# A change to a kernel

A Trainium2 kernel in Tile. Each change is traced through the code before it is run; then its result is given, and at the end why.

## The inputs

From the reference program:

~~~python
D_MODEL = 1024
BATCH = 1
SEQ = 256
DEPTH = 1
N_META = 16
BLOCK = 128
PAD_FRONT = BLOCK - N_META
HEAD_DIM = 64
FOX_HEADS = 8
SWA_Q_HEADS = 8
SWA_KV_HEADS = 2
WINDOW = 128
N_BUCKETS = 32
MAX_DISTANCE = 128
D_FF = 2816
EPS = 1e-6
NEG = -1e30
FORGET_BIAS_INIT = 2.0
FOX_W = FOX_HEADS * HEAD_DIM
SWA_QW = SWA_Q_HEADS * HEAD_DIM
SWA_KVW = SWA_KV_HEADS * HEAD_DIM
D_IN = 3 * FOX_W + FOX_HEADS + SWA_QW + 2 * SWA_KVW + 2 * D_MODEL
DEPTH_2 = 2
N_MIXERS = 2
N_A = (DEPTH_2 + 1) // 2
N_B = DEPTH_2 // 2
CHUNK = 128
A_WIDTH = D_MODEL
A_GROUPS = 8
A_GROUP_DIM = A_WIDTH // A_GROUPS
N_HEADS = 8
HEAD_DIM_2 = D_MODEL // N_HEADS // 2
V_HEAD_DIM = 2 * HEAD_DIM_2
QK_WIDTH = N_HEADS * 2 * HEAD_DIM_2
V_WIDTH = N_HEADS * V_HEAD_DIM
Q_BLOCK = 128
ROT_DIM = HEAD_DIM_2 // 4
ROPE_THETA = 500000.0
D_FF_2 = 4 * D_MODEL
PLE_DIM = 256
MAX_POS_OFFSET = 4096
RMS_EPS = 1e-6
LN_EPS = 1e-5
SUBLN_EPS = 1e-5
_drawn_inputs = setup_inputs
def setup_inputs(seed=0):
    out = dict(first_inputs(seed))
    for name, value in second_inputs(seed + 1).items():
        if name != "x":
            out[name + "_2"] = value
    return out
def setup_inputs(seed=0):
    import zlib
    import numpy as np
    out = dict(_drawn_inputs(seed))
    spreads = {}
    factors = {'forget_bias': 28.88,
     'fox_q_norm': 3.124,
     'fox_k_norm': 3.106,
     'swa_q_norm': 5.824,
     'swa_k_norm': 6.53,
     'swa_sinks': 8.0,
     'g_ple_pre_2': 4.957,
     'a_ln_g_2': 3.549,
     'a_ln_b_2': 7.77,
     'b_lam_q1_2': 8.0,
     'b_lam_k1_2': 4.471,
     'b_lam_q2_2': 8.0,
     'b_subln_g_2': 2.701,
     'ple_b_gate_2': 25.636}
    for name, (base, spread) in spreads.items():
        noise = np.random.default_rng([zlib.crc32(name.encode()), seed]).standard_normal(out[name].shape)
        drawn = base * np.exp(spread * noise) if base else spread * noise
        out[name] = __import__('jax').numpy.asarray(drawn.astype(out[name].dtype))
    for name, factor in factors.items():
        out[name] = (out[name] * factor).astype(out[name].dtype)
    return out
~~~

## The kernel

This version passes the check below. Parts that the changes do not touch are left out, as marked.

~~~python
import math
from collections import deque
from contextlib import ExitStack
import numpy as np
import concourse.bass as bass
import concourse.tile as tile
from concourse import mybir
from concourse._compat import with_exitstack
F32 = mybir.dt.float32
F32R = mybir.dt.float32r
I32 = mybir.dt.int32
ACT = mybir.ActivationFunctionType
ALU = mybir.AluOpType
PSUM = bass.MemoryType.PSUM
D = 1024
KD = 8
T = 272
M0 = 16
S = 256
# ... lines 20 to 25 stand in the diff
OH0 = 271
OH1 = 383
OHL = OH0 + OH1
TOK3 = [(0, 128), (128, 128), (256, 16)]
TOK2 = [(0, 128), (128, 128)]
PC = {}
def _pcols():
    n = 0
    for name in ["ffn1_norm", "mix_norm", "ffn2_norm"]:
        PC[name] = n
        n += 8
    for name in ["g_mix_pre", "g_mix_post", "g_ffn_pre", "g_ffn_post", "g_ple_pre", "g_ple_post", "ple_b_gate"]:
        for i in range(2):
            PC[name, i] = n
            n += 8
    for name in ["fox_q_norm", "fox_k_norm", "swa_q_norm", "swa_k_norm", "forget_bias", "subln_g"]:
        PC[name] = n
        n += 1
    for name, w in [("swa_sinks", 8), ("lam_q", 2), ("lam_k", 2), ("w_fa", 64)]:
        PC[name] = n
        n += w
    PC["end"] = n
_pcols()
CC = {"ident": 0, "ones": 128, "bones": 256, "mask": 258, "tril": 530, "invf": 658, "sgn": 659, "end": 660}
def _constants():
    c = np.zeros((128, CC["end"]), np.float32)
# ... lines 52 to 81 left out
def kernel_body(ctx, tc, hT_in, w_in_all, par_in, cst_in, oh_in, tab_in, pT_in, pos_in,
                           ln_in, wsT_in, out, plan, upto=99):
    nc = tc.nc
    PEe, V, A, G = nc.tensor, nc.vector, nc.scalar, nc.gpsimd
    perm = ctx.enter_context(tc.tile_pool(name="perm", bufs=1))
# ... lines 87 to 107 left out
    def prep_hi(u, n=1, dst=None):
        if u < n_units:
            h = dst if dst is not None else whl_p.tile([128, 1024], F32R, name="wh", tag="wh", bufs=LOOK + 3)
            for c in parts(n):
                A.activation(out=h[:, c], in_=stage[u][:, c], func=ACT.Copy)
            whi[u] = h
    def prep_lo(u, n=1, dst=None):
        if u < n_units:
            l = dst if dst is not None else whl_p.tile([128, 1024], F32R, name="wl", tag="wl", bufs=LOOK + 2)
# ... lines 117 to 133 left out
    side = []
    def start(gen):
        s = [0, gen, False]
        side.append(s)
        return s
    def step(s):
        try:
            s[0] = next(s[1])
            if s[0] is None:
                s[0] = 1
        except StopIteration:
            s[2] = True
            side.remove(s)
    def pump():
        for s in list(side):
# ... lines 149 to 151 left out
    def drain(s=None):
        if s is None:
            while side:
                for x in list(side):
                    if not x[2]:
                        step(x)
        else:
            while not s[2]:
                step(s)
# ... lines 161 to 177 left out
    def gemm(name, groups, K, rhs, ncol, evac, spare=0, extra=(), keep=1):
        held, out, nb = [], [], 0
        extra = dict(extra)
        def take(g, ps):
            stages = [evac(m, ps[i][:, 0:ncol]) or [] for i, m in enumerate(g)]
            for j in range(max(len(x) for x in stages) - keep):
                for x in stages:
                    if j < len(x) - keep:
                        x[j]()
            for f in held:
                f()
            held[:] = [x[j] for j in range(-keep, 0) for x in stages if x]
            if len(g) > 1:
                while held:
                    held.pop(0)()
        late = spare > 0
        for n, g in enumerate(groups):
            ps = []
            for i in range(len(g)):
                if i >= 4 or (len(g) == 1 and spare):
                    spare -= len(g) == 1
                    ps.append(aux("o"))
                else:
                    ps.append(mmps())
            for k in range(K):
                xh, xl = rhs(k)
                for i, m in enumerate(g):
                    if extra.get(nb) == "calm":
                        st["look"] = 1
                    elif nb in extra:
                        ahead(extra[nb])
                    nb += 1
                    wh, wl = block(name, k, m)
                    mm3(ps[i][:, 0:ncol], wh, wl, xh, xl, k == 0, k == K - 1)
            out.append((g, ps))
            if n or not late:
                for o in out:
                    take(*o)
                out = []
        for f in held:
            f()
# ... lines 219 to 235 left out
    load(0, FIRST)
    nc.sync.dma_start(out=hT[:, 1:4], in_=hv[:, 1:4])
    load(1)
    nc.sync.dma_start(out=hT[:, 4:6], in_=hv[:, 4:6])
    load(2)
    nc.sync.dma_start(out=hT[:, 6:8], in_=hv[:, 6:8])
    for u in range(3, NST):
        load(u)
    nc.sync.dma_start(out=cst, in_=cst_in)
    ident = C("ident", 128)
    ones = C("ones", 128)
    nhalf = perm.tile([128, 32], F32, name="nhalf")
    G.memset(nhalf, -0.5)
    scrap = perm.tile([128, 1], F32, name="scrap")
    def split_x(src, gcol, hi, lo):
        A.activation(out=hi, in_=src, func=ACT.Copy, scale=gcol)
        V.scalar_tensor_tensor(out=lo, in0=src, scalar=gcol, in1=hi.bitcast(F32), op0=ALU.mult, op1=ALU.subtract)
    def split_hi(src, hi):
        A.activation(out=hi, in_=src, func=ACT.Copy)
    def split_lo(src, hi, lo):
        V.tensor_tensor(out=lo, in0=src, in1=hi.bitcast(F32), op=ALU.subtract)
    def split(src, hi, lo):
        split_hi(src, hi)
        split_lo(src, hi, lo)
    def split_xh(src, gcol, hi):
        A.activation(out=hi, in_=src, func=ACT.Copy, scale=gcol)
# ... lines 262 to 268 stand in the diff
        def square(self, src, s=None):
            s = s if s is not None else tt([128, self.ncol], "acc" if self.n == 0 else "sq", bufs=2 if self.n == 0 else 4)
            A.activation(out=s, in_=src, func=ACT.Square)
            if self.n == 0:
                self.acc = s
            self.s.append(s)
            self.n += 1
        def accum(self, i):
            if 0 < i < KD - self.sep:
                V.tensor_tensor(out=self.acc, in0=self.acc, in1=self.s[i], op=ALU.add)
        def later(self):
            for i in range(1, KD - self.sep):
                self.accum(i)
                yield 2
        def add(self, src):
            self.square(src)
            self.accum(self.n - 1)
    res = {}
    def norm_gen(sq, ncol, eps, waits, copy=True):
        toks = TOK3 if ncol == T else TOK2
        if waits[0]:
            yield waits[0]
        sa, sb = aux("t"), aux("s")
        one = sq.sep == 0
        st = [sa[:, 0:1], sa[:, 1:2] if one else sb[:, 0:1], sb[:, 1:2]]
        def stat(b, src, first, last):
# ... lines 295 to 297 left out
        for x in parts[:-1]:
            stat(0, x, x is parts[0], False)
            stat(1, x, x is parts[0], False)
        if waits[1]:
            yield waits[1]
# ... lines 303 to 305 left out
        if ncol == T:
            for x in parts:
                stat(2, x, x is parts[0], x is parts[-1])
# ... lines 309 to 311 left out
        G.tensor_tensor(out=r[:, 0:2], in0=r[:, 0:2], in1=nhalf[:, 0:2], op=ALU.pow)
        if ncol == T:
            G.tensor_tensor(out=r[0:16, 2:3], in0=r[0:16, 2:3], in1=nhalf[0:16, 0:1], op=ALU.pow)
        res["r"] = r
        if waits[2]:
            yield waits[2]
# ... lines 318 to 321 left out
        if copy:
            R = tt([128, T], "R")
            A.activation(out=R[:, 0:ncol], in_=rp[:, 0:ncol], func=ACT.Copy)
# ... lines 325 to 328 left out
    def xr(c0, ncol):
        h, l = xt["h"], xt["l"]
        return lambda k: (h[:, k, c0:c0 + ncol], l[:, k, c0:c0 + ncol])
    def resid(c0, gnext, sq):
        def f(m, ps):
            h = hT[:, m, c0:]
            hi, lo, g = xt["h"][:, m, c0:], xt["l"][:, m, c0:], P(gnext, m)
# ... lines 336 to 344 left out
    def finish(c0=M0):
        for k in range(KD):
            nc.sync.dma_start(out=out[k * 128:(k + 1) * 128, :], in_=hT[:, k, c0:c0 + S])
    sch = ctx.enter_context(tc.manual_schedule())
    touch(ACT.Silu)
# ... lines 350 to 372 left out
    def first_squares():
        for k in range(KD - SQ0, KD):
            square_x(k)
            yield 1
    start(first_squares())
    def swiglu(tag, ncol, sq, gnext, after):
# ... lines 379 to 384 left out
        def evac(m, ps):
            drain(rg)
# ... lines 387 to 389 left out
            if m < FF:
                pend[m] = t
                return [lambda: A.activation(out=t, in_=t, func=ACT.Silu), lambda: None]
# ... lines 393 to 397 left out
        touch(ACT.Silu)
        gemm(tag + "_w_in", [[0, FF, 1, FF + 1]] + [[m] for j in range(2, FF) for m in (j, FF + j)],
             KD, xr(c0, ncol), ncol, evac, 2)
# ... lines 401 to 403 left out
        gemm(tag + "_w_out", [[m] for m in range(KD)], FF,
             lambda k: (ah[k // per][:, k % per], al[k // per][:, k % per]), ncol, resid(c0, gnext, sq2))
# ... lines 406 to 408 left out
    def bias_vectors():
# ... lines 410 to 416 left out
        yield 24
        e = big.tile([8, OHL], F32, name="eb", tag="ep")
        for c0, n in ((0, OH0), (OH0, OH1)):
            ps = aux("t")
            PEe.matmul(ps[0:8, 0:n], lhsT=tab, rhs=oh[:, c0:c0 + n], start=True, stop=True)
            A.activation(out=e[:, c0:c0 + n], in_=ps[0:8, 0:n], func=ACT.Copy)
            yield 3
# ... lines 424 to 427 left out
        yield 3
        le = tt([128, 2], "le", bufs=1)
        A.activation(out=le, in_=ps[:, 0:2], func=ACT.Exp)
        yield 8
# ... lines 432 to 438 left out
    if upto == 1:
        return finish()
# ... lines 441 to 451 left out
    def mixer(sq, gnext):
        rg = start(norm_gen(sq, T, EPS, WAITS['mix']))
        x = xr(0, T)
        xs = xr(M0, S)
        s0 = big.tile([128, 1744], F32, name="s0", tag="slot0")
        kn = s0[:, 0:1088].rearrange("p (k t) -> p k t", k=4)
        kbn = s0[:, 1088:1360]
        vbn = s0[:, 1360:1744].rearrange("p (k t) -> p k t", k=3)
        qn = slot(1, [128, 4, T], F32, "qn")
        vn = slot(2, [128, 3, 512], F32, "vn")
        gate = [slot(3, [128, 8, S], F32, "ga"), slot(4, [128, 8, S], F32, "gb")]
        of = slot(5, [128, 2, 4, S], F32R, "of")
        osw = slot(6, [128, 2, 4, S], F32R, "osw")
        sb = [slot(7, [128, 4, 416], F32, "sb"), big.tile([128, 4, 416], F32, name="sbf", tag="f")]
        qbn = big.tile([128, 4, T], F32, name="qbn", tag="ep")
        hnk = big.tile([16, 4, T], F32R, name="hnk", tag="pT")
        nck = hnk[0:8, 2:4]
        def evac_R(ps, out):
            V.tensor_tensor(out=out, in0=ps, in1=res["R"][:, T - ps.shape[1]:], op=ALU.mult)
        class HeadNorm:
            def __init__(self):
                self.dst, self.g, self.sp = [], [], None
            def add(self, ps, dst, gcol):
                drain(rg)
                evac_R(ps, dst)
                s = ta([128, T], "hsq")
                A.activation(out=s, in_=dst, func=ACT.Square)
                self.dst.append(dst)
# ... lines 480 to 486 stand in the diff
                    o = self.rows * b + 2 * i
                    PEe.matmul(self.sp[0:n, o:o + 2], lhsT=s[:, c0:c0 + n], rhs=C("bones", 2), start=True, stop=True)
            def gen(self):
                r = self.rows
                m = tt([128, 48], "hm", bufs=1)
                for n, o, c in ((128, 0, 2 * r), (16, 2 * r, r)):
# ... lines 493 to 499 stand in the diff
                hh = hnk[:, 0:2]
                split(ph[0:r, 0:T], hh[0:r, 0], hh[0:r, 1])
                yield 4
                for i, (dst, g) in enumerate(zip(self.dst, self.g)):
                    pb = aux("o")
                    e = sel[0:r, 128 * i:128 * i + 128]
                    PEe.matmul(pb[:, 0:T], lhsT=e, rhs=hh[0:r, 0], start=True, stop=False)
# ... lines 507 to 512 stand in the diff
        gemm("wk", [[0, 1, 2, 3]], KD, x, T, lambda m, ps: pend.append(hn.add(ps, kn[:, m], P("fox_k_norm"))))
        gemm("wq", [[m] for m in range(4)], KD, x, T, lambda m, ps: pend.append(hn.add(ps, qn[:, m], gq[:, 0:1])))
        for j in range(2):
            d, o = sb[j], ebr.offset + 4 * j * OHL
            for dst, off, step, n in ((d[:, :, 0:144], 127, 8 * OHL - 1, 144), (d[:, :, 144:160], 0, 8 * OHL, 16),
                                      (d[:, :, 160:416], OH0 + 127, 8 * OHL - 1, 256)):
                nc.sync.dma_start(out=dst, in_=bass.AP(ebr.tensor, o + off, [[step, 128], [OHL, 4], [1, n]]))
        pf = mmps()
        for k in range(KD):
            xh, xl = x(k)
            mm3(pf[0:8, 0:T], wfa[:, 0, 8 * k:8 * k + 8], wfa[:, 1, 8 * k:8 * k + 8], xh, xl, k == 0, k == KD - 1)
        for g in pend:
            drain(g)
        hg = start(hn.gen())
        def forget():
            z = ta([8, T], "fz")
            V.tensor_tensor(out=z, in0=pf[0:8, 0:T], in1=res["R"][0:8, :], op=ALU.mult)
# ... lines 530 to 547 stand in the diff
        pend = []
        gemm("wqb", [[m] for m in range(4)], KD, x, T, lambda m, ps: pend.append(hn2.add(ps, qbn[:, m], gq[:, 1:2])))
        gemm("wkb", [[0]], KD, x, T, lambda m, ps: pend.append(hn2.add(ps, kbn, P("swa_k_norm"))))
        def v_gen(raw, dst, c0):
            yield 3
            pv = aux("t")
            for b, (t0, n) in enumerate(TOK3):
                PEe.transpose(pv[0:n, 128 * b:128 * b + 128], raw[:, t0:t0 + n], ident)
            A.activation(out=dst[:, 0:2, c0:c0 + 128], in_=pv[:, 0:256].rearrange("p (b c) -> p b c", b=2), func=ACT.Copy)
            A.activation(out=dst[0:16, 2, c0:c0 + 128], in_=pv[0:16, 256:384], func=ACT.Copy)
        def evac_v(dst):
            def f(m, ps):
                raw = big.tile([128, T], F32, name="raw", tag="sin" if m % 2 else "cos")
                evac_R(ps, raw)
                start(v_gen(raw, dst, 128 * m))
            return f
        gemm("wvb", [[0]], KD, x, T, evac_v(vbn))
        for g in pend:
            drain(g)
# ... lines 567 to 573 stand in the diff
            heads.append((h, r, qn[r, h // 2], kn[r, h // 2], vn[:, :, 64 * h:64 * h + 64], None, of, h // 2, h % 2))
        for t in range(4):
            for j in range(2):
                r = slice(64 * j, 64 * j + 64)
                heads.append((t + 4 * j, r, qbn[r, t], kbn[r, :], vbn[:, :, 64 * j:64 * j + 64],
                              sb[j][:, t], osw, t, j))
        hs = {}
        def at_a(i):
            h, r, q, k, v, bias, o, t, j = heads[i]
            if bias is None:
                pb = mmps()
                e8 = idr[0:8, h:h + 1].to_broadcast([8, 128])
                PEe.matmul(pb[:, 0:T], lhsT=e8, rhs=nck[:, 0], start=True, stop=False)
                PEe.matmul(pb[:, 0:T], lhsT=e8, rhs=nck[:, 1], start=False, stop=True)
                fb = ta([128, 416], "fb")
                V.tensor_tensor(out=fb[:, 0:144], in0=pb[:, 0:144], in1=C("mask", 272)[:, 128:272], op=ALU.add)
                V.tensor_tensor(out=fb[:, 144:416], in0=pb[:, 0:272], in1=C("mask", 272), op=ALU.add)
            else:
                fb = bias
            sc = aux("s")
            PEe.matmul(sc[:, 0:144], lhsT=q[:, 16:144], rhs=k[:, 0:144], start=True, stop=True)
            PEe.matmul(sc[:, 144:416], lhsT=q[:, 144:272], rhs=k, start=True, stop=True)
            n = ta([128, 418], "ns")
            p = ta([128, 418], "pr")
            mx = tt([128, 8], "mx")
            w = 0 if bias is None else 1
# ... lines 600 to 602 left out
            for b, (o0, s0_, l) in enumerate(((0, 0, 144), (145, 144, 272))):
                V.tensor_tensor_reduce(out=n[:, o0:o0 + l], in0=sc[:, s0_:s0_ + l], in1=fb[:, s0_:s0_ + l], scale=-1.0,
                                       scalar=nsink[:, h:h + 1] if w else 3e38, op0=ALU.add, op1=ALU.min,
                                       accum_out=mx[:, b:b + 1])
                A.activation(out=p[:, o0:o0 + l + w], in_=n[:, o0:o0 + l + w], func=ACT.Exp, scale=-1.0,
                             bias=mx[:, b:b + 1], accum_out=mx[:, 2 + b:3 + b])
            hs[i] = (p, mx)
        def at_b(i):
            p, mx = hs[i]
# ... lines 612 to 615 left out
            hs[i] = p
        def at_c(i):
            j = heads[i][8]
            p = hs[i]
            if j == 0:
                hs["o"] = aux("o")
            po = hs["o"]
            pt = aux("t")
            PEe.transpose(pt[:, 0:128], p[:, 0:128], ident)
            PEe.transpose(pt[:, 128:256], p[:, 145:273], ident)
            PEe.transpose(pt[:, 256:384], p[:, 273:401], ident)
            PEe.transpose(po[0:16, 256:384], p[:, 128:144], ident)
            PEe.transpose(po[0:16, 384:512], p[:, 401:417], ident)
            t = big.tile([128, 384], F32, name="pt", tag="pt" if i % 2 else "praw")
            tc_ = tt([16, 256], "ptc")
            A.activation(out=t, in_=pt[:, 0:384], func=ACT.Copy)
            A.activation(out=tc_, in_=po[0:16, 256:512], func=ACT.Copy)
            hs[i] = (t, tc_, po)
        def at_e(i):
            h, r, q, k, v, bias, o, t, j = heads[i]
            pt, pc, po = hs.pop(i)
            o0, o1 = po[r, 0:128], po[r, 128:256]
            PEe.matmul(o0, lhsT=v[:, 0], rhs=pt[:, 0:128], start=True, stop=False)
            PEe.matmul(o0, lhsT=v[0:16, 1], rhs=pc[:, 0:128], start=False, stop=True)
            PEe.matmul(o1, lhsT=v[:, 0], rhs=pt[:, 128:256], start=True, stop=False)
            PEe.matmul(o1, lhsT=v[:, 1], rhs=pt[:, 256:384], start=False, stop=False)
            PEe.matmul(o1, lhsT=v[0:16, 2], rhs=pc[:, 128:256], start=False, stop=True)
# ... lines 643 to 661 stand in the diff
                t = tt([128, T], "t")[:, 0:S]
                evac_R(ps, t)
                A.activation(out=gate[g][:, m], in_=t, func=ACT.Tanh, scale=0.5)
            return f
        gemm("wga", [[m] for m in range(KD)], KD, xs, S, evac_gate(0))
        gemm("wgb", [[m] for m in range(KD)], KD, xs, S, evac_gate(1))
        yh = slot(0, [128, KD, S], F32R, "yh")
        yl = slot(1, [128, KD, S], F32R, "yl")
        yf = slot(2, [128, KD, S], F32, "yf")
        def evac_f(m, ps):
            V.scalar_tensor_tensor(out=yf[:, m], in0=gate[0][:, m], scalar=1.0, in1=ps, op0=ALU.add, op1=ALU.mult)
        def evac_s(m, ps):
            t = ta([128, T], "t")[:, 0:S]
            V.scalar_tensor_tensor(out=t, in0=gate[1][:, m], scalar=1.0, in1=ps, op0=ALU.add, op1=ALU.mult)
            V.tensor_tensor(out=t, in0=t, in1=yf[:, m], op=ALU.add)
            return [lambda: split_hi(t, yh[:, m]), lambda: split_lo(t, yh[:, m], yl[:, m])]
        singles = [[m] for m in range(KD)]
        gemm("wbf", singles, 4, lambda k: (of[:, 0, k], of[:, 1, k]), S, evac_f)
        drain()
        gemm("wbs", singles, 4, lambda k: (osw[:, 0, k], osw[:, 1, k]), S, evac_s)
        new_x()
        sq2 = Sq(S, 0)
        gemm("w_out", [[0, 1, 2, 3], [4], [5], [6], [7]], KD, lambda k: (yh[:, k], yl[:, k]), S, resid(M0, gnext, sq2))
        return sq2
    sq = mixer(sq, "ffn2_norm")
    if upto == 2:
        return finish()
    late = {}
    def late_loads():
        w = big.tile([128, 2, KD, 128], F32, name="wsb", tag="slot3")
# ... lines 692 to 701 left out
    if upto == 3:
        return finish()
    FIRST4 = [[0, 1, 2, 3]] + [[m] for m in range(4, KD)]
    hs_ = hT[:, :, M0:]
    class Post:
# ... lines 707 to 710 left out
        def evac(self, m, ps):
            self.sq.add(ps)
            A.activation(out=self.f[:, m], in_=ps, func=ACT.Copy, scale=P(self.g, m))
        def finish(self, gnext, filler=None, catch=()):
            rg = start(norm_gen(self.sq, S, EPS, (1, 2, 3) if filler else (0, 0, 0), False))
            if filler:
                filler()
            drain(rg)
            R = res["Rp"][:, 0:S]
            if not gnext:
                for m in range(0, KD, 2):
                    t = slot(m // 2, [128, 2, S], F32, "t2")
                    h = hs_[:, m:m + 2]
                    for j in range(m, m + 2):
                        A.activation(out=self.f[:, j], in_=self.f[:, j], func=ACT.Copy, scale=P(self.g, j))
                    V.tensor_tensor(out=t, in0=self.f[:, m:m + 2], in1=R.unsqueeze(1).to_broadcast([128, 2, S]), op=ALU.mult)
                    V.tensor_tensor(out=h, in0=h, in1=t, op=ALU.add)
                    nc.sync.dma_start(out=out[m * 128:(m + 2) * 128, :].rearrange("(a p) t -> p a t", p=128), in_=h)
                return None
            new_x()
            sq2 = Sq(S, 0)
            st["look"] = LOOK
            for m in range(KD + 1):
                if m in catch:
                    ahead()
                if m < KD:
                    t = tt([128, T], "t")[:, 0:S]
                    h = hs_[:, m]
                    if self.raw:
                        V.scalar_tensor_tensor(out=t, in0=self.f[:, m], scalar=P(self.g, m), in1=R, op0=ALU.mult, op1=ALU.mult)
                    else:
                        V.tensor_tensor(out=t, in0=self.f[:, m], in1=R, op=ALU.mult)
                    V.tensor_tensor(out=h, in0=h, in1=t, op=ALU.add)
                    A.activation(out=xt["h"][:, m, M0:], in_=h, func=ACT.Copy, scale=P(gnext, m))
                    sq2.square(h, self.f[:, m])
                if m:
                    i = m - 1
                    V.scalar_tensor_tensor(out=xt["l"][:, i, M0:], in0=hs_[:, i], scalar=P(gnext, i),
                                           in1=xt["h"][:, i, M0:].bitcast(F32), op0=ALU.mult, op1=ALU.subtract)
            start(sq2.later())
            return sq2
    def proj_tokens(name, m0, evac, rg):
        h, l = xt["h"], xt["l"]
        ps = {(f, b): mmps() for f in range(2) for b in range(2)}
        for k in range(KD):
            for f in range(2):
                wh, wl = block(name, k, m0 + 4 * f, 4)
                for b in range(2):
                    c = slice(M0 + 128 * b, M0 + 128 * b + 128)
# ... lines 760 to 762 left out
                    PEe.matmul(o, lhsT=xl, rhs=wh, start=False, stop=k == KD - 1)
        drain(rg)
        for b in range(2):
            for f in range(2):
                evac(b, f, ps[f, b])
    pl = {}
    def ple_load(i):
        raw = big.tile([128, 2, S], F32, name="praw", tag="praw")
        G.dma_start(out=raw, in_=pT_in[:, i * 2 * S:(i + 1) * 2 * S].rearrange("p (k t) -> p k t", k=2))
        pl["p"] = big.tile([128, 2, 2, S], F32R, name="pT", tag="pT")
        split(raw, pl["p"][:, 0], pl["p"][:, 1])
        pl["e"] = big.tile([128, KD, S], F32, name="ep", tag="ep")
    def ple_proj(i, ms):
        def evac(m, ps):
            A.activation(out=pl["e"][:, m], in_=ps, func=ACT.Copy)
        gemm(("proj", i), [[m] for m in ms], 2, lambda k: (pl["p"][:, 0, k], pl["p"][:, 1, k]), S, evac)
    def ple(i, sq, gnext):
        rg = start(norm_gen(sq, S, EPS, WAITS['ple']))
        po = Post(("g_ple_post", i), True)
        def evac(m, ps):
            drain(rg)
            t = ta([128, T], "t")[:, 0:S]
            V.tensor_tensor(out=t, in0=ps, in1=res["R"][:, 0:S], op=ALU.mult)
            def product():
                V.tensor_tensor(out=po.f[:, m], in0=t, in1=pl["e"][:, m], op=ALU.mult)
                po.sq.square(po.f[:, m])
# ... lines 789 to 796 stand in the diff
        al = [slot(4 + j, [128, 8, S], F32R, "rl") for j in range(4)]
        def evac(m, ps):
            drain(rg)
            t = ta([128, T], "t")[:, 0:S]
            V.scalar_tensor_tensor(out=t, in0=ps, scalar=0.0, in1=res["R"][:, 0:S], op0=ALU.max, op1=ALU.mult)
            hi, lo = ah[m // 8][:, m % 8], al[m // 8][:, m % 8]
            return [lambda: A.activation(out=t, in_=t, func=ACT.Square), lambda: split_hi(t, hi),
                    lambda: split_lo(t, hi, lo)]
        gemm(("up", i), [[0, 1, 2, 3, 4]] + [[m] for m in range(5, FF2)], KD, xr(M0, S), S, evac, 1)
# ... lines 806 to 812 stand in the diff
        touch(ACT.Gelu_apprx_tanh)
        v = slot(1, [128, 2, D], F32, "gv")
        u = slot(0, [128, KD, S], F32, "gu")
        yh = slot(2, [128, KD, S], F32R, "gyh")
        yl = slot(4, [128, KD, S], F32R, "gyl")
        ws, bs, ln = late["ws"], late["bs"], late["ln"]
        def evac_v(b, f, ps):
            A.activation(out=v[:, b, 512 * f:512 * f + 512], in_=ps, func=ACT.Gelu_apprx_tanh, scale=res["r"][:, b:b + 1])
        proj_tokens("a_w_in", 8, evac_v, rg)
        def layernorm():
            yield 2
            for b in range(2):
                st6 = tt([128, 2, 6], "bst")
                for f in range(2):
                    V.bn_stats(out=st6[:, f], in_=v[:, b, 512 * f:512 * f + 512])
                mv = tt([128, 4], "mv")
                V.bn_aggr(out=mv[:, 0:2], in_=st6)
                V.tensor_scalar(out=mv[:, 2:3], in0=mv[:, 1:2], scalar1=1e-5, scalar2=None, op0=ALU.add)
                G.tensor_tensor(out=mv[:, 2:3], in0=mv[:, 2:3], in1=nhalf[:, 0:1], op=ALU.pow)
                yield 3
                V.tensor_scalar(out=v[:, b], in0=v[:, b], scalar1=mv[:, 0:1], scalar2=mv[:, 2:3], op0=ALU.subtract, op1=ALU.mult)
                yield 3
                V.tensor_tensor(out=v[:, b], in0=v[:, b], in1=ln[:, 0], op=ALU.mult)
                yield 3
                V.tensor_tensor(out=v[:, b], in0=v[:, b], in1=ln[:, 1], op=ALU.add)
                yield 3
        lg = start(layernorm())
        def spatial(g, ps):
            for b in range(2):
                PEe.matmul(ps[:, 128 * b:128 * b + 128], lhsT=v[:, b, 128 * g:128 * g + 128], rhs=ws[:, g], start=True, stop=True)
            t = ta([128, T], "s")[:, 0:S]
            def mix():
                V.tensor_tensor(out=t.rearrange("p (b c) -> p b c", b=2), in0=ps[:, 0:S].rearrange("p (b c) -> p b c", b=2),
                                in1=bs[:, g].unsqueeze(1).to_broadcast([128, 2, 128]), op=ALU.add)
                V.tensor_tensor(out=t, in0=t, in1=u[:, g], op=ALU.mult)
                split_hi(t, yh[:, g])
            return [mix, lambda: split_lo(t, yh[:, g], yl[:, g])]
        def evac_u(m, ps):
            t = tt([128, T], "t")[:, 0:S]
            V.tensor_tensor(out=t, in0=ps, in1=res["R"][:, 0:S], op=ALU.mult)
            A.activation(out=u[:, m], in_=t, func=ACT.Gelu_apprx_tanh)
            if m >= 4:
                drain(lg)
                return spatial(m - 4, aux("o"))
        gemm("a_w_in", [[m] for m in range(KD)], KD, xr(M0, S), S, evac_u, 2)
        rest = [spatial(g, aux(t)) for g, t in ((4, "o"), (5, "o"), (6, "s"), (7, "t"))]
        for i in range(5):
            if i < 4:
                rest[i][0]()
            if i:
# ... lines 863 to 869 stand in the diff
        return finish()
    def rotary_tables():
        pi = late["pos"]
        a, n, t = ta([128, S], "ra"), ta([128, S], "rn"), ta([128, S], "rt")
        yield 6
        V.tensor_copy(out=a, in_=pi)
        cos = big.tile([128, S], F32, name="cos", tag="cos")
        sin = big.tile([128, S], F32, name="sin", tag="sin")
        V.tensor_scalar(out=a, in0=a, scalar1=C("invf", 1), scalar2=None, op0=ALU.mult)
        V.tensor_scalar(out=n, in0=a, scalar1=1.0 / (2 * math.pi), scalar2=12582912.0, op0=ALU.mult, op1=ALU.add)
        V.tensor_scalar(out=n, in0=n, scalar1=12582912.0, scalar2=None, op0=ALU.subtract)
        yield 6
        c1 = 6.28125
        c2 = float(np.float32(round((2 * math.pi - c1) * 2 ** 20) / 2 ** 20))
        c3 = 2 * math.pi - c1 - c2
        for cc in (c1, c2, c3):
            V.scalar_tensor_tensor(out=a, in0=n, scalar=-cc, in1=a, op0=ALU.mult, op1=ALU.add)
        V.tensor_scalar(out=a, in0=a, scalar1=3.1415925, scalar2=-3.1415925, op0=ALU.min, op1=ALU.max)
        yield 6
        A.activation(out=sin, in_=a, func=ACT.Sin)
        A.activation(out=t, in_=a, func=ACT.Sin, scale=0.5)
        yield 6
        V.tensor_tensor(out=t, in0=t, in1=t, op=ALU.mult)
        V.tensor_scalar(out=cos, in0=t, scalar1=-2.0, scalar2=1.0, op0=ALU.mult, op1=ALU.add)
        V.tensor_scalar(out=sin, in0=sin, scalar1=C("sgn", 1), scalar2=None, op0=ALU.mult)
        rot["c"], rot["s"] = cos, sin
    sq = sqrelu(0, sq, lambda: start(rotary_tables()))
    if upto == 5:
        return finish()
    sq = ple(0, sq, ("g_mix_pre", 1))
    if upto == 6:
        return finish()
    def diff(sq):
# ... lines 903 to 906 left out
        def evac_v(b, f, ps):
            A.activation(out=v[:, b, 512 * f:512 * f + 512], in_=ps, func=ACT.Copy, scale=res["r"][:, b:b + 1])
        def table():
            yield 7
            touch(ACT.Exp)
        start(table())
        proj_tokens("qkv", 16, evac_v, rg)
        R = res["R"][:, 0:S]
        rc, rs = rot["c"], rot["s"]
        V.tensor_tensor(out=rc, in0=rc, in1=R, op=ALU.mult)
        V.tensor_tensor(out=rs, in0=rs, in1=R, op=ALU.mult)
        swap = list(range(8, 16)) + list(range(8)) + list(range(16, 32))
        def dt(i, shape, name):
            return big.tile(shape, F32, name=name, tag=f"slot{i}")
        work = [dt(3 + j, [128, 2048], "dw") for j in range(2)]
        qk = {}
        def two(a):
            return a.unsqueeze(1).to_broadcast([128, 2, S])
        def evac_qk(h, ps):
            ps = ps.rearrange("p (a b) -> p a b", a=2)
            d = work[h % 2][:, 0:512].rearrange("p (a b) -> p a b", a=2)
            t = slot(5 + h % 2, [128, 2, S], F32, "sw")
            V.stream_shuffle(out=t, in_=ps, mask=swap)
            V.tensor_tensor(out=t, in0=t, in1=two(rs), op=ALU.mult)
            V.tensor_tensor(out=d, in0=ps, in1=two(rc), op=ALU.mult)
            V.tensor_tensor(out=d, in0=d, in1=t, op=ALU.add)
            qk[h, 0], qk[h, 1] = d[:, 0], d[:, 1]
# ... lines 934 to 940 stand in the diff
            for c in range(2):
                r = slice(64 * c, 64 * c + 64)
                PEe.matmul(sc[c][:, 0:128], lhsT=q[r, 0:128], rhs=k[r, 0:128], start=True, stop=True)
                PEe.matmul(sc[c][:, 128:384], lhsT=q[r, 128:256], rhs=k[r, :], start=True, stop=True)
            for c in range(2):
                n = w[:, 512 + 384 * c:896 + 384 * c]
                p = w[:, 1280 + 384 * c:1664 + 384 * c]
                for b, (c0, l, mk) in enumerate(((0, 128, C("mask", 272)[:, 144:272]), (128, 256, C("mask", 272)[:, 16:272]))):
                    i = 2 * b + c
                    V.tensor_tensor_reduce(out=n[:, c0:c0 + l], in0=sc[c][:, c0:c0 + l], in1=mk, scale=-0.125, scalar=3e38,
                                           op0=ALU.add, op1=ALU.min, accum_out=mx[:, i:i + 1])
# ... lines 952 to 974 stand in the diff
            PEe.matmul(po[:, 128:256], lhsT=at[:, 128:256], rhs=vh(0), start=True, stop=False)
            PEe.matmul(po[:, 128:256], lhsT=at[:, 256:384], rhs=vh(1), start=False, stop=True)
            o = ta([128, T], "s")[:, 0:S]
            for b in range(2):
                A.activation(out=o[:, 128 * b:128 * b + 128], in_=po[:, 128 * b:128 * b + 128], func=ACT.Square,
                             accum_out=mx[:, 12 + b:13 + b])
            V.tensor_scalar(out=mx[:, 12:14], in0=mx[:, 12:14], scalar1=1.0 / 128, scalar2=1e-5, op0=ALU.mult, op1=ALU.add)
            G.tensor_tensor(out=mx[:, 12:14], in0=mx[:, 12:14], in1=nhalf[:, 0:2], op=ALU.pow)
# ... lines 983 to 993 stand in the diff
            ps = aux("o") if h == 0 else mmps()
            for j in range(2):
                for k in range(KD):
                    wh, wl = block("qkv", k, h + 8 * j)
                    mm3(ps[:, S * j:S * j + S], wh, wl, *xq(k), k == 0, k == KD - 1)
            evac_qk(h, ps)
            last = start(head(h))
        po = Post(("g_mix_post", 1))
        ple_load(1)
        def heads(k):
# ... lines 1004 to 1010 stand in the diff
    if upto == 7:
        return finish()
    sq = sqrelu(1, sq, lambda: None)
    if upto == 8:
        return finish()
    ple(1, sq, None)
def _pack(inputs, plan, n_units):
    w = {}
    f = lambda n: np.asarray(inputs[n])
    w["ffn1_w_in"], w["ffn1_w_out"] = f("ffn1_w_in")[0], f("ffn1_w_out")[0]
    w["ffn2_w_in"], w["ffn2_w_out"] = f("ffn2_w_in")[0], f("ffn2_w_out")[0]
    wi = f("w_in")[0]
    order = [h for t in range(4) for h in (t, t + 4)]
    w["wq"], w["wk"], w["wv"], wfa = wi[:, 0:512], wi[:, 512:1024], wi[:, 1024:1536], wi[:, 1536:1544]
    w["wqb"] = wi[:, 1544:2056].reshape(D, 8, 64)[:, order].reshape(D, 512)
    w["wkb"], w["wvb"] = wi[:, 2056:2184], wi[:, 2184:2312]
    w["wga"], w["wgb"] = wi[:, 2312:3336], wi[:, 3336:4360]
    w["wbf"] = f("w_branch_fox")[0]
    w["wbs"] = f("w_branch_swa")[0].reshape(8, 64, D)[order].reshape(512, D)
    w["w_out"] = f("w_out")[0]
    w["a_w_in"], w["a_w_out"] = f("a_w_in_2")[0], f("a_w_out_2")[0]
    w["qkv"], w["w_o"] = f("b_w_qkv_2")[0], f("b_w_o_2")[0]
    for i in range(2):
        w["up", i], w["down", i] = f("f_w_up_2")[i], f("f_w_down_2")[i]
        w["proj", i], w["pgate", i] = f("ple_w_proj_2")[i], f("ple_w_gate_2")[i]
# ... lines 1036 to 1085 left out
~~~

## The check

Each version is built for the chip and then run in the instruction-level simulator with its race detector on. The run must end, and the outputs must be finite and agree with the reference within bounds. A version can fail by a data race, a semaphore race, a deadlock, NaN or inf, wrong values, a read of memory that it has not written, or a refusal by the build. The simulator fills memory that was never written with NaN and refuses most reads of bytes that still belong to an earlier tile. Tile gives a tile its slot at its first write; tiles of one tag take their slots in the order in which the code first writes them, while other ready work may be reordered; a deadlock over slots is found when the kernel is built.

## Change 1, to the kernel above

~~~diff
--- before.py
+++ after.py
@@ -20,6 +20,10 @@
 FF = 22
 FF2 = 32
 NEG = -1e30
+TUNE = {'hn': {16: 28, 10: 18}, 'hs': 3, 'at': (4, 2, 3, 3), 'tb': (20,), 'fg': (2, 2, 2, 2),
+        'head': (5, 4, 3, 4, 3, 5, 3), 'head0': 9,
+        'x_wo': {40: 'slot6', 48: 'slot3', 56: 'slot7'}, 'x_ao': {40: 'slot6', 48: 'slot3', 56: 'slot7'},
+        'x_dn': {233: 'slot0', 237: 'slot4', 241: 'slot1'}, 'x_pg': {48: 'calm'}, 'catch': (2, 4, 6)}
 WAITS = {'ffn1': (31, 1, 5), 'ffn2': (32, 1, 5), 'mix': (24, 2, 5), 'gmlp': (6, 1, 2), 'diff': (13, 1, 2), 'ple': (37, 1, 4), 'up': (40, 1, 5)}
 EPS = 1e-6
 LAMBDA_INIT = 0.8 - 0.6 * math.exp(-0.3 * 1)
@@ -262,7 +266,7 @@
     def split_xl(src, gcol, hi, lo):
         V.scalar_tensor_tensor(out=lo, in0=src, scalar=gcol, in1=hi.bitcast(F32), op0=ALU.mult, op1=ALU.subtract)
     def touch(func):
-        A.activation(out=scrap, in_=nhalf[:, 0:1], func=func)
+        A.activation(out=scrap, in_=nhalf[:, 0:1], func=func, scale=-1.0)
     class Sq:
         def __init__(self, ncol, sep=1):
             self.n, self.ncol, self.s, self.sep = 0, ncol, [], sep
@@ -480,7 +484,7 @@
                 self.g.append(gcol)
                 return start(self.stat(len(self.dst) - 1, s))
             def stat(self, i, s):
-                yield 3 + 2 * (i % 4)
+                yield TUNE['hs'] + 2 * (i % 4)
                 if self.sp is None:
                     self.sp = aux("s")
                 for b, (c0, n) in enumerate(TOK3):
@@ -493,7 +497,7 @@
                     V.tensor_scalar(out=m[0:n, o:o + c], in0=self.sp[0:n, o:o + c], scalar1=1.0 / 64, scalar2=EPS,
                                     op0=ALU.mult, op1=ALU.add)
                     G.tensor_tensor(out=m[0:n, o:o + c], in0=m[0:n, o:o + c], in1=nhalf[0:n, 0:c], op=ALU.pow)
-                yield 8 + 2 * r
+                yield TUNE['hn'][r]
                 ph = aux("t")
                 for b, (c0, n) in enumerate(TOK3):
                     PEe.transpose(ph[0:r, c0:c0 + n], m[0:n, r * b:r * b + r], ident[0:n, 0:n])
@@ -507,6 +511,10 @@
                     PEe.matmul(pb[:, 0:T], lhsT=e, rhs=hh[0:r, 1], start=False, stop=True)
                     V.scalar_tensor_tensor(out=dst, in0=dst, scalar=g, in1=pb[:, 0:T], op0=ALU.mult, op1=ALU.mult)
                     yield 2
+        def table():
+            yield TUNE['tb'][0]
+            touch(ACT.Ln)
+        start(table())
         hn = HeadNorm()
         hn.rows = 16
         pend = []
@@ -530,18 +538,20 @@
             V.tensor_scalar(out=z, in0=z, scalar1=P("forget_bias", 0, 1, 8), scalar2=None, op0=ALU.add)
             e = ta([8, T], "fe")
             V.scalar_tensor_tensor(out=e, in0=z, scalar=-1.0, in1=z, op0=ALU.mult, op1=ALU.min)
-            yield 2
+            yield TUNE['fg'][0]
             A.activation(out=e, in_=e, func=ACT.Exp)
-            yield 2
+            yield TUNE['fg'][1]
             V.tensor_scalar(out=e, in0=e, scalar1=1.0, scalar2=None, op0=ALU.add)
             A.activation(out=e, in_=e, func=ACT.Ln)
-            yield 2
+            yield TUNE['fg'][2]
             V.scalar_tensor_tensor(out=e, in0=z, scalar=0.0, in1=e, op0=ALU.min, op1=ALU.subtract)
             c = ta([8, T], "fc")
             V.tensor_tensor_scan(out=c, data0=ones[0:8, 0:1].to_broadcast([8, T]), data1=e, initial=0.0, op0=ALU.mult, op1=ALU.add)
-            yield 2
+            yield TUNE['fg'][3]
             V.tensor_scalar(out=c, in0=c, scalar1=-1.0, scalar2=None, op0=ALU.mult)
             split(c, nck[:, 0], nck[:, 1])
+            yield 4
+            touch(ACT.Tanh)
         start(forget())
         hn2 = HeadNorm()
         hn2.rows = 10
@@ -567,7 +577,9 @@
         drain(hg)
         hg2 = start(hn2.gen())
         gemm("wv", [[m] for m in range(4)], KD, x, T, evac_v(vn))
-        drain()
+        for s in list(side):
+            if s is not hg2:
+                drain(s)
         heads = []
         for h in range(8):
             r = slice(64 * (h % 2), 64 * (h % 2) + 64)
@@ -643,19 +655,22 @@
             if j:
                 split(po[:, 0:256], o[:, 0, t], o[:, 1, t])
         def attn_gen():
+            w = TUNE['at']
             at_a(0)
-            yield 4
+            yield w[0]
             at_b(0)
             for i in range(16):
+                if i == 7:
+                    drain(hg2)
                 if i < 15:
                     at_a(i + 1)
-                    yield 2
+                    yield w[1]
                 at_c(i)
-                yield 3
+                yield w[2]
                 if i < 15:
                     at_b(i + 1)
                 at_e(i)
-                yield 3
+                yield w[3]
         ag = start(attn_gen())
         def evac_gate(g):
             def f(m, ps):
@@ -789,8 +804,8 @@
             return [lambda: A.activation(out=t, in_=t, func=ACT.Sigmoid, bias=P(("ple_b_gate", i), m)), product,
                     lambda: po.sq.accum(m)]
         touch(ACT.Sigmoid)
-        gemm(("pgate", i), [[0, 1, 2, 3, 4], [5], [6], [7]], KD, xr(M0, S), S, evac, 1, {48: "calm"}, 2)
-        return po.finish(gnext, None, (2, 4, 6))
+        gemm(("pgate", i), [[0, 1, 2, 3, 4], [5], [6], [7]], KD, xr(M0, S), S, evac, 1, TUNE["x_pg"], 2)
+        return po.finish(gnext, None, TUNE["catch"])
     def sqrelu(i, sq, after):
         rg = start(norm_gen(sq, S, EPS, WAITS['up']))
         ah = [slot(j, [128, 8, S], F32R, "rh") for j in range(4)]
@@ -806,7 +821,7 @@
         after()
         po = Post(("g_ffn_post", i))
         gemm(("down", i), [[m] for m in range(KD)], FF2, lambda k: (ah[k // 8][:, k % 8], al[k // 8][:, k % 8]), S, po.evac, 0,
-             {233: "slot0", 237: "slot4", 241: "slot1"})
+             TUNE["x_dn"])
         return po.finish(("g_ple_pre", i), lambda: ple_proj(i, range(4, 8)))
     def gmlp(sq):
         rg = start(norm_gen(sq, S, EPS, WAITS['gmlp']))
@@ -863,7 +878,7 @@
                 rest[i - 1][1]()
         ple_load(0)
         po = Post(("g_mix_post", 0))
-        gemm("a_w_out", FIRST4, KD, lambda k: (yh[:, k], yl[:, k]), S, po.evac, 0, {40: "slot6", 48: "slot3", 56: "slot7"})
+        gemm("a_w_out", FIRST4, KD, lambda k: (yh[:, k], yl[:, k]), S, po.evac, 0, TUNE["x_ao"])
         return po.finish(("g_ffn_pre", 0), lambda: ple_proj(0, range(4)))
     sq = gmlp(sq)
     if upto == 4:
@@ -934,7 +949,7 @@
         def head(h):
             w = work[h % 2]
             q, k = qk[h, 0], qk[h, 1]
-            yield 5
+            yield TUNE['head'][0] if h else TUNE['head0']
             mx = tt([128, 16], "dmx")
             sc = [aux("s"), aux("t")]
             pr = []
@@ -952,23 +967,23 @@
                     A.activation(out=p[:, c0:c0 + l], in_=n[:, c0:c0 + l], func=ACT.Exp, scale=-1.0, bias=mx[:, i:i + 1],
                                  accum_out=mx[:, 4 + i:5 + i])
                 pr.append(p)
-            yield 4
+            yield TUNE['head'][1]
             V.reciprocal(out=mx[:, 8:12], in_=mx[:, 4:8])
             V.tensor_scalar(out=mx[:, 8:12].rearrange("p (b c) -> p b c", c=2)[:, :, 1], in0=mx[:, 8:12].rearrange("p (b c) -> p b c", c=2)[:, :, 1],
                             scalar1=rot["lam"], scalar2=None, op0=ALU.mult)
             for b, (c0, l) in enumerate(((0, 128), (128, 256))):
                 A.activation(out=pr[1][:, c0:c0 + l], in_=pr[1][:, c0:c0 + l], func=ACT.Copy, scale=mx[:, 9 + 2 * b:10 + 2 * b])
-            yield 3
+            yield TUNE['head'][2]
             for b, (c0, l) in enumerate(((0, 128), (128, 256))):
                 V.scalar_tensor_tensor(out=pr[0][:, c0:c0 + l], in0=pr[0][:, c0:c0 + l], scalar=mx[:, 8 + 2 * b:9 + 2 * b],
                                        in1=pr[1][:, c0:c0 + l], op0=ALU.mult, op1=ALU.subtract)
-            yield 4
+            yield TUNE['head'][3]
             pt = aux("o")
             for j in range(3):
                 PEe.transpose(pt[:, 128 * j:128 * j + 128], pr[0][:, 128 * j:128 * j + 128], ident)
             at = pr[1]
             A.activation(out=at, in_=pt[:, 0:384], func=ACT.Copy)
-            yield 3
+            yield TUNE['head'][4]
             po = aux("o")
             vh = lambda b: v[:, b, 128 * h:128 * h + 128]
             PEe.matmul(po[:, 0:128], lhsT=at[:, 0:128], rhs=vh(0), start=True, stop=True)
@@ -983,11 +998,11 @@
             for b in range(2):
                 A.activation(out=o[:, 128 * b:128 * b + 128], in_=po[:, 128 * b:128 * b + 128], func=ACT.Copy,
                              scale=mx[:, 12 + b:13 + b])
-            yield 5
+            yield TUNE['head'][5]
             for b in range(2):
                 PEe.transpose(po[:, 256 + 128 * b:384 + 128 * b], o[:, 128 * b:128 * b + 128], ident)
             split_xh(po[:, 256:512], rot["g"], oh_[:, h])
-            yield 3
+            yield TUNE['head'][6]
             split_xl(po[:, 256:512], rot["g"], oh_[:, h], ol_[:, h])
         xq = xr(M0, S)
         for h in range(KD):
@@ -1004,7 +1019,7 @@
             if k == KD - 1:
                 drain(last)
             return oh_[:, k], ol_[:, k]
-        gemm("w_o", FIRST4, KD, heads, S, po.evac, 0, {40: "slot6", 48: "slot3", 56: "slot7"})
+        gemm("w_o", FIRST4, KD, heads, S, po.evac, 0, TUNE["x_wo"])
         drain()
         return po.finish(("g_ffn_pre", 1), lambda: ple_proj(1, range(4)))
     sq = diff(sq)
~~~

### Trace

1. The hunks, in order.
- `TUNE` is a new module dict of integers, tuples and maps.
- `touch` gains `scale=-1.0`; it reads `nhalf` and writes `scrap`.
- `stat`: `3` becomes `TUNE['hs']`. `gen`: `8 + 2 * r` becomes `TUNE['hn'][r]`, which moves the `aux("t")` transposes and everything after them.
- The mixer gains a generator `table()` with `touch(ACT.Ln)`.
- `forget` takes its four yields from `TUNE['fg']`, then gains `yield 4` and `touch(ACT.Tanh)`.
- `drain()` after `wv` becomes a drain of everything except `hg2`.
- `attn_gen` takes yields from `TUNE['at']` and adds `drain(hg2)` at `i == 7`.
- pgate, down, `a_w_out` and `w_o` take maps from `TUNE`.
- `head` takes its yields from `TUNE`, and head 0 begins with `TUNE['head0']`.

2. Values that only moved. `hs` is 3, `fg` is four 2s, and `at` is (4, 2, 3, 3) against 4, 2, 3, 3. `head` is (5, 4, 3, 4, 3, 5, 3), which matches the old numbers in sequence. `x_pg`, `x_dn`, `x_ao`, `x_wo` and `catch` equal the removed literals. Sharing one dict over two layers is harmless, because `gemm` runs `extra = dict(extra)` and never writes it. The real changes are `hn`, `head0`, the touches and the drain.

3. Are the keys of `hn` complete? `r = self.rows`, with `hn.rows = 16` and `hn2.rows = 10`. The dict has 16: 28 and 10: 18. The old values were 40 and 28. No KeyError arises.

4. Does `touch` stay finite? `G.memset(nhalf, -0.5)` writes all 32 columns. The Trainium skill, in "ScalarE: Activation LUTs", gives `func(scale * in + bias)`, so the argument is +0.5. Ln(0.5) is -0.693, whereas Ln(-0.5) would have been NaN. Tanh, Silu, Sigmoid, Gelu and Exp of 0.5 are finite. `scrap` is only written in the printed lines. An immediate scale is legal. Each real Exp, Ln or Tanh still gets its own table load where needed, so the touches only shift timing.

5. Does `table()` collide by name or leave work behind? The one in `diff` is local to that function. The mixer's waits 20, touches, and ends. The list drain after `wv` would catch it in any case.

6. Fox norm moved forward. `hg` starts before `wqb` (32 blocks). Taking one pump per block (the body of `pump` is left out in part), its first step is at pump 1, `ph` at 29, and the first `pb` at 33, inside `wkb`. Its inputs include `m`, written by V and G in the first step, and `sel` and `ident`. Tile tracks the transposes' read of `m`, so an earlier emission only makes PE wait. V and G operations on `m` are already emitted, so there is no cycle. `wqb`, `wkb` and `wvb` pass no `spare`, so no group gemm holds an "o" bank. `v_gen` and `ph` both take "t" and finish with it in one emitted stretch. `drain(hg)` still precedes `hg2`, so `hm` (bufs=1) and `hnk[:, 0:2]` are reused in order.

7. Does the partial drain omit something attention needs? At that point `side` can hold `v_gen`s, `forget`, `table` and `hg2`. `for s in list(side)` iterates over a copy, and `drain(s)` loops `while not s[2]`, so removal from `side` is safe. The `v_gen` of the last `wv` evacuation was started inside the gemm, so it is in the copy. Thus `vn`, `vbn` and `nck` are emitted before `at_a(0)`. Only the in-place updates of `qbn` and `kbn` may remain.

8. Can attention read unnormalised `qbn` or `kbn`? Heads 0 to 7 use `qn`, `kn`, `vn`. Index 8 is the first with `qbn[r, t], kbn[r, :]`. Trip i=0 calls `at_a(1)`. Trip i=6 calls `at_a(7)`. Trip i=7 runs `drain(hg2)`, then `at_a(8)`. So every update precedes the first read in emission. Trip i=15 calls no `at_a`. That closes the order.

9. Is a nested drain inside a generator safe? `attn_gen` steps `hg2`, not itself, so there is no "generator already executing". `hg2` stands ahead of `ag` in `side`, so a pump's copied list has passed it when `ag` drains it. If it ended earlier, `s[2]` is True and the loop does nothing.

10. Could `hg2` hold a PSUM tile across attention and lock it? `hg2` takes its first step during `wv`, releasing `sp` on "s" there. `ph` is at pump 19, and the `pb`s are at 23, 25, 27, 29 and 31 of the 32 blocks in `wv`. Only the closing StopIteration remains, or about one `pb` if the count slips. `ag` first takes "o" in `at_c(0)`, six counts after its start, when those are gone. Even a late `pb` is filled and read in one stretch. It would need a second "o" slot only if `po` were live; the count of slots is in left-out lines, but the arithmetic keeps the two apart.

11. Does `hh` or `nck` overlap? `hh = hnk[:, 0:2]` and `nck = hnk[0:8, 2:4]` are disjoint columns of one tile. Both are emitted before the head reads, apart from any tail of `hg2` that reads `hh` alone.

12. Head 0 in `diff` is later by 4. The steps of head 0 fall at pumps 1, 10, 14, 17, 21, 24, 29 and 32. Head 1 starts after 16 blocks: 17, 22, 26, 29, 33, 36, 41, 44. Does `evac_qk(2)`, after pump 32, overwrite `work[0][:, 0:512]` while it is needed? `q` and `k` are read at pump 10. Columns 512 up are rewritten by head 2 at pump 38, past head 0's last step at 32. Safe.

13. The "o" banks there: head 0's `po` lives from 24 to 32, and head 1's `pt` comes at 33. The two do not cross even with one slot. The `sc` tiles are read at pump 10 and 22, with no crossing.

14. The `dmx` tag is tighter. Head 0's `mx` is last used at pump 24, and head 1 first writes its own at 22; formerly the last use was 20. One slot would deadlock: V would wait at 22 for operations behind it. The default of `tt` is left out. Yet `"le"` and `"hm"` name `bufs=1` explicitly, which indicates a default above 1. Two slots suffice, since head 2's `mx` is at 38. The step closes on that evidence, less firmly than the others.

15. The delayed head's other temporaries: `ta([128, T], "s")` is written at 24 and read at 29; head 1 writes its own at 36. `last` and the `drain(last)` in `heads(k)` concern the final head only, whose waits are unchanged.

16. Weighing. No printed line gives a fault. The riskiest new access is `at_a(8)` reading `qbn` and `kbn` with `hg2` left undrained; `if i == 7: drain(hg2)` closes it. The residual risk is a slot deadlock on `dmx` or "o", both resting on unseen buffer counts. The forecast is that the version passes.

Verdict before the run: it passes the check (chance of passing: 87 in 100).

### Result

The version passed the check.

## Why change 1 passed

A near version produced NaN or inf:

~~~text
NonfiniteError: dt.float32@nhalf_94_set:[[32, 128], [1, 1]]_acted has 128 nan elements, 100%
~~~

From that version to this one:

~~~diff
--- before.py
+++ after.py
@@ -267,5 +267,5 @@
         V.scalar_tensor_tensor(out=lo, in0=src, scalar=gcol, in1=hi.bitcast(F32), op0=ALU.mult, op1=ALU.subtract)
     def touch(func):
-        A.activation(out=scrap, in_=nhalf[:, 0:1], func=func)
+        A.activation(out=scrap, in_=nhalf[:, 0:1], func=func, scale=-1.0)
     class Sq:
         def __init__(self, ncol, sep=1):
~~~

The easiest place to break was `touch(ACT.Ln)`. `touch` reads `nhalf[:, 0:1]`, which `G.memset(nhalf, -0.5)` fills with -0.5. The Trainium skill, in "ScalarE: Activation LUTs", gives `func(scale * in + bias)`. With `scale=-1.0` the argument is +0.5, and Ln(0.5) is about -0.693, which is finite. Silu, Sigmoid, Tanh, Exp and Gelu are finite at either sign, so Ln is the one printed touch that needs a positive argument.

The near version differs only in lacking `scale=-1.0`. Ln(-0.5) is NaN. The message names `nhalf`, the tensor that `touch` reads, "acted", with 128 nan elements, 100%: one column on 128 partitions, the size of `nhalf[:, 0:1]`. It names no function, so Ln is inferred from the arithmetic.

The rule deciding the near version is the check's failure by NaN or inf, which the run applied to the result of an instruction. No printed line reads `scrap`, so the NaN would probably not have reached an output; its effect on a chip was not run.

The other risk, attention reading `qbn` and `kbn` before `hg2` has normalised them, is closed by `drain(hg2)` at `i == 7`, ahead of `at_a(8)`. A version without that drain: not run.

The trace in hindsight. The forecast was right. Step 4 decided it: +0.5 into `touch`, and "Ln(-0.5) would have been NaN", which is what the near version's run showed. Steps 6, 10 and 12 to 15 count pumps although part of the body of `pump` and all of `block` are left out. Step 14 guessed that the default slot count of `tt` is above 1, and step 10 left the "o" slot count open. The pass settles that no slot deadlock arises on `dmx` or "o" as built, but not how many slots each has. Step 16 called the read in `at_a(8)` riskiest; the near version's fault lay in `touch` instead.

To carry over. When a table-preloading dummy activation gains a new function, evaluate that function at the dummy's actual argument, `scale * in + bias`, since this checker rejects NaN even in a scratch result that no printed line reads.
